# A change to a kernel

A Trainium2 kernel in Tile. Each change is traced through the code before it is run; then its result is given, and at the end why.

## The inputs

From the reference program:

~~~python
D_MODEL = 2048
BATCH = 1
SEQ = 512
DEPTH = 1
CHUNK = 64
PLE_DIM = 256
EPS = 1e-6
ATT_HEAD_DIM = 64
ATT_WIDTH = D_MODEL // 2
ATT_HEADS = ATT_WIDTH // ATT_HEAD_DIM
BAND_CHUNKS = 9
MAX_REL_DIST = 256
GLA_HEADS = 4
GLA_WIDTH = D_MODEL // 2
GLA_DV = GLA_WIDTH // GLA_HEADS
GLA_KEY_WIDTH = GLA_WIDTH // 2
GLA_DK = GLA_KEY_WIDTH // GLA_HEADS
GLA_GATE_RANK = 16
GLA_GATE_TAU = 16.0
MIX_WIDTH = ATT_WIDTH + GLA_WIDTH
IN_SPLITS = (ATT_WIDTH, ATT_WIDTH, ATT_WIDTH,
             GLA_KEY_WIDTH, GLA_KEY_WIDTH,
             GLA_WIDTH, GLA_WIDTH,
             GLA_GATE_RANK)
IN_PROJ_WIDTH = sum(IN_SPLITS)
D_FF = 5632
CONV_WIDTH = 3
kernel_name = "hybrid_chunked_attn_gla_convffn_ple"
_drawn_inputs = setup_inputs
def setup_inputs(seed: int = 0) -> dict:
    key = jax.random.key(seed)
    ks = jax.random.split(key, 20)
    f32 = jnp.float32
    def nrm(k, shape, scale):
        return jax.random.normal(k, shape, f32) * scale
    def gain(k, shape):
        return 1.0 + 0.05 * jax.random.normal(k, shape, f32)
    return {
        "x": nrm(ks[0], (BATCH, SEQ, D_MODEL), 1.0),
        "p": nrm(ks[1], (DEPTH, BATCH, SEQ, PLE_DIM), 1.0),
        "norm_mix_w": gain(ks[2], (DEPTH, D_MODEL)),
        "w_in": nrm(ks[3], (DEPTH, D_MODEL, IN_PROJ_WIDTH), D_MODEL ** -0.5),
        "att_rel_bias": nrm(ks[4], (DEPTH, ATT_HEADS, 2 * MAX_REL_DIST + 1), 0.3),
        "w_gla_gate_up": nrm(ks[5], (DEPTH, GLA_GATE_RANK, GLA_KEY_WIDTH), GLA_GATE_RANK ** -0.5),
        "b_gla_gate": nrm(ks[6], (DEPTH, GLA_KEY_WIDTH), 0.5),
        "gla_norm_w": gain(ks[7], (DEPTH, GLA_DV)),
        "w_out": nrm(ks[8], (DEPTH, MIX_WIDTH, D_MODEL), MIX_WIDTH ** -0.5),
        "norm_ffn_w": gain(ks[9], (DEPTH, D_MODEL)),
        "w_ffn_up": nrm(ks[10], (DEPTH, D_MODEL, 2 * D_FF), D_MODEL ** -0.5),
        "w_ffn_conv": nrm(ks[11], (DEPTH, CONV_WIDTH, 2 * D_FF), CONV_WIDTH ** -0.5),
        "b_ffn_conv": nrm(ks[12], (DEPTH, 2 * D_FF), 0.02),
        "w_ffn_down": nrm(ks[13], (DEPTH, D_FF, D_MODEL), D_FF ** -0.5),
        "norm_ple_w": gain(ks[14], (DEPTH, D_MODEL)),
        "w_ple_gate": nrm(ks[15], (DEPTH, D_MODEL, D_MODEL), D_MODEL ** -0.5),
        "w_ple_proj": nrm(ks[16], (DEPTH, PLE_DIM, D_MODEL), PLE_DIM ** -0.5),
        "final_norm_w": gain(ks[17], (D_MODEL,)),
    }
def setup_inputs(seed=0):
    import zlib
    import numpy as np
    out = dict(_drawn_inputs(seed))
    spreads = {}
    factors = {'gla_norm_w': 2.707, 'b_ffn_conv': 4.21, 'norm_ple_w': 21.289, 'att_rel_bias': 3.219}
    for name, (base, spread) in spreads.items():
        noise = np.random.default_rng([zlib.crc32(name.encode()), seed]).standard_normal(out[name].shape)
        drawn = base * np.exp(spread * noise) if base else spread * noise
        out[name] = __import__('jax').numpy.asarray(drawn.astype(out[name].dtype))
    for name, factor in factors.items():
        out[name] = (out[name] * factor).astype(out[name].dtype)
    return out
~~~

## The kernel

This version passes the check below.

~~~python
from contextlib import ExitStack
import concourse.bass as bass
import concourse.tile as tile
from concourse import mybir
from concourse.masks import make_identity
from concourse._compat import with_exitstack
F32 = mybir.dt.float32
F32R = mybir.dt.float32r
I32 = mybir.dt.int32
AF = mybir.ActivationFunctionType
ALU = mybir.AluOpType
P = 128
T = 512
D = 2048
KD = D // P
CHUNK = 64
NCH = T // CHUNK
TT = T // P
EPS = 1e-6
DFF = 5632
FB = DFF // P
GROUPS = (4, 8, 8, 8, 8, 8)
TAU = 16.0
NEG = -1.0e30
@with_exitstack
def encoder_block(ctx: ExitStack, tc: tile.TileContext, A, out):
    nc = tc.nc
    PSUM = bass.MemoryType.PSUM
    cp = ctx.enter_context(tc.tile_pool(name="const", bufs=1))
    hp = ctx.enter_context(tc.tile_pool(name="h", bufs=1))
    xp = ctx.enter_context(tc.tile_pool(name="x", bufs=1))
    wp = ctx.enter_context(tc.tile_pool(name="w", bufs=3))
    tp = ctx.enter_context(tc.tile_pool(name="tmp", bufs=2))
    pm = ctx.enter_context(tc.tile_pool(name="pm", bufs=4, space=PSUM))
    pa = ctx.enter_context(tc.tile_pool(name="pa", bufs=4, space=PSUM))
    ident = cp.tile([P, P], F32, name="ident")
    make_identity(nc, ident)
    ones = cp.tile([P, P], F32, name="ones")
    nc.gpsimd.memset(ones, 1.0)
    epst = cp.tile([P, 1], F32, name="epst")
    nc.gpsimd.memset(epst, EPS)
    warm = cp.tile([P, 1], F32, name="warm")
    nc.scalar.activation(warm, ones[:, 0:1], AF.Copy)
    pw = pa.tile([P, T], F32, tag="aux", name="pw")
    for _ in range(11):
        nc.tensor.matmul(pw[:, :P], ones, ones, start=True, stop=True)
    acc = cp.tile([P, T], F32, name="acc")
    rb = cp.tile([P, T], F32, name="rb")
    rtok = cp.tile([P, TT], F32, name="rtok")
    def psum_mm(name):
        return pm.tile([P, T], F32, tag="mm", name=name)
    def psum_aux(name):
        return pa.tile([P, T], F32, tag="aux", name=name)
    def wtile(src, name, parts=1, between=None, dst=None):
        n = src.shape[1]
        raw = wp.tile([P, 1024], F32, tag="wr", name=name + "_r")
        if dst is None:
            dst = [wp.tile([P, 1024], F32R, tag=t, name=name + t) for t in ("wh", "wl")]
        hi, lo = dst
        w = n // parts
        for i in range(parts):
            if i and between is not None:
                between()
            c = slice(i * w, (i + 1) * w)
            nc.sync.dma_start(raw[:, c], src[:, c])
            nc.scalar.activation(hi[:, c], raw[:, c], AF.Copy)
            nc.vector.tensor_tensor(lo[:, c], raw[:, c], hi[:, c].bitcast(F32), ALU.subtract)
        return hi, lo
    def mm3(po, whi, wlo, act, start, stop):
        nc.tensor.matmul(po, whi, act[:, 0, :], start=start, stop=False)
        nc.tensor.matmul(po, whi, act[:, 1, :], start=False, stop=False)
        nc.tensor.matmul(po, wlo, act[:, 0, :], start=False, stop=stop)
    def proj(po, srcs, acts, name, order=None):
        nk = len(acts)
        order = list(order or range(nk))
        per = 8
        tiles = {}
        for i, kt in enumerate(order):
            h = kt // per
            if h not in tiles:
                tiles[h] = srcs[h] if isinstance(srcs[h], tuple) else wtile(srcs[h], f"{name}_{h}")
            hi, lo = tiles[h]
            o = (kt % per) * P
            mm3(po, hi[:, o:o + P], lo[:, o:o + P], acts[kt], i == 0, i == nk - 1)
    def split(dst, src):
        nc.scalar.activation(dst[:, 0, :], src, AF.Copy)
        nc.vector.tensor_tensor(dst[:, 1, :], src, dst[:, 0, :].bitcast(F32), ALU.subtract)
    def split_scaled(dst, src, col):
        nc.scalar.activation(dst[:, 0, :], src, AF.Copy, scale=col)
        nc.vector.scalar_tensor_tensor(dst[:, 1, :], src, col, dst[:, 0, :].bitcast(F32), ALU.mult, ALU.subtract)
    def sq_acc(src, first, cl=slice(0, T)):
        if first:
            nc.scalar.activation(acc[:, cl], src, AF.Square)
        else:
            s = tp.tile([P, T], F32, tag="sq", name="sq")[:, cl]
            nc.scalar.activation(s, src, AF.Square)
            nc.vector.tensor_tensor(acc[:, cl], acc[:, cl], s, ALU.add)
    def rstd_tok(parts, n, dst):
        nt = parts[0].shape[1] // P
        ms = psum_aux("ms")
        for t in range(nt):
            for i, sumsq in enumerate(parts):
                nc.tensor.matmul(ms[:, t:t + 1], sumsq[:, t * P:(t + 1) * P], ones[:, 0:1],
                                 start=i == 0, stop=i == len(parts) - 1)
        w = tp.tile([P, 3 * TT], F32, tag="tok", name="tok")
        a, y, t = w[:, 0:nt], w[:, TT:TT + nt], w[:, 2 * TT:2 * TT + nt]
        nc.vector.tensor_scalar(a, ms[:, 0:nt], 1.0 / n, EPS, ALU.mult, ALU.add)
        nc.scalar.activation(y, a, AF.Sqrt)
        nc.vector.reciprocal(y, y)
        nc.vector.tensor_tensor(t, y, y, ALU.mult)
        nc.vector.scalar_tensor_tensor(t, t, -0.5, a, ALU.mult, ALU.mult)
        nc.vector.scalar_tensor_tensor(dst, t, 1.5, y, ALU.add, ALU.mult)
    def rstd_bc(rt):
        nt = rt.shape[1]
        dg = tp.tile([P, T], F32, tag="dg", name="dg", bufs=1)
        for t in range(nt):
            nc.vector.tensor_scalar(dg[:, t * P:(t + 1) * P], ident, rt[:, t:t + 1], None, ALU.mult)
        pb = psum_aux("pb")[:, :nt * P]
        nc.tensor.matmul(pb, ones, dg[:, :nt * P], start=True, stop=True)
        return pb
    def rstd_wide(sumsq, n, dst):
        c = sumsq.shape[1]
        ms = psum_aux("msw")[:, :c]
        nc.tensor.matmul(ms, ones, sumsq, start=True, stop=True)
        nc.scalar.activation(dst, ms, AF.Ln, scale=1.0 / n, bias=epst)
        a = tp.tile([P, T], F32, tag="nwa", name="nwa", bufs=1)[:, :c]
        t = tp.tile([P, T], F32, tag="dg", name="nwt", bufs=1)[:, :c]
        nc.vector.tensor_scalar(a, ms, 1.0 / n, EPS, ALU.mult, ALU.add)
        nc.scalar.activation(dst, dst, AF.Exp, scale=-0.5)
        nc.vector.tensor_tensor(t, dst, dst, ALU.mult)
        nc.vector.scalar_tensor_tensor(t, t, -0.5, a, ALU.mult, ALU.mult)
        nc.vector.scalar_tensor_tensor(dst, t, 1.5, dst, ALU.add, ALU.mult)
    def slot(i, name, dt=F32R):
        return hp.tile([P, 2, T], dt, tag=f"h{i}", name=name)
    def xslot(i, name):
        return xp.tile([P, T], F32, tag=f"x{i}", name=name)
    cols = cp.tile([P, 4 * KD + 6], F32, name="cols")
    nmix, nffn, nple, nfin = (cols[:, i * KD:(i + 1) * KD] for i in range(4))
    bgate = cols[:, 4 * KD:4 * KD + 4]
    gnw = cols[:, 4 * KD + 4:4 * KD + 6]
    h1 = []
    def load_input(kt):
        if kt == 0:
            nc.sync.dma_start(cols, A["cols"])
        xt = xslot(kt, f"x0_{kt}")
        nc.sync.dma_start(xt, A["x"][kt])
        h = slot(kt, f"h1_{kt}")
        split_scaled(h, xt, nmix[:, kt:kt + 1])
        h1.append(h)
        return xt
    def vproj(src, V, start=False):
        for c in range(2):
            ps = [psum_mm(f"v{c}_{t}") for t in range(TT)]
            for kp in range(KD // 2):
                first = start and c == 0
                xs = []
                if first and kp > 0:
                    xs.append(load_input(2 * kp))
                hi, lo = wtile(src[c, kp], f"wv{c}_{kp}", 2 if first and kp < 2 else 1,
                               (lambda: xs.append(load_input(0))) if first and kp == 0 else None)
                if first:
                    xs.append(load_input(2 * kp + 1))
                    sq_acc(xs[0], kp == 0)
                    sq_acc(xs[1], False)
                    if kp == KD // 2 - 1:
                        first_stats()
                for j in range(2):
                    kt = 2 * kp + j
                    wh = hi[:, j * T:(j + 1) * T]
                    wl = lo[:, j * T:(j + 1) * T]
                    for t in range(TT):
                        sl = slice(t * P, (t + 1) * P)
                        nc.tensor.matmul(ps[t], h1[kt][:, 0, sl], wh, start=kt == 0, stop=False)
                        nc.tensor.matmul(ps[t], h1[kt][:, 0, sl], wl, start=False, stop=False)
                        nc.tensor.matmul(ps[t], h1[kt][:, 1, sl], wh, start=False, stop=kt == KD - 1)
            for t in range(TT):
                nc.scalar.activation(V[:, t, c * T:(c + 1) * T], ps[t], AF.Copy, scale=rtok[:, t:t + 1])
    def first_stats():
        rstd_tok([acc], D, rtok)
        nc.scalar.activation(rb, rstd_bc(rtok), AF.Copy)
    onorm = []
    def gate_block(j):
        pr = psum_mm("pr")
        proj(pr, [A["w_blk"][24 + j, i] for i in range(2)], h1, f"wr{j}")
        r = tp.tile([P, T], F32, tag="sq", name="r")
        nc.vector.tensor_tensor(r, pr, rb, ALU.mult)
        nc.scalar.activation(r, r, AF.Silu)
        nc.vector.tensor_tensor(onorm[j], onorm[j], r, ALU.mult)
    with ExitStack() as mix:
        vp = mix.enter_context(tc.tile_pool(name="v", bufs=1))
        with ExitStack() as gctx:
            gp = gctx.enter_context(tc.tile_pool(name="gla", bufs=1))
            reset = gp.tile([P, T], F32, name="reset")
            nc.gpsimd.memset(reset, 1.0)
            nc.gpsimd.memset(reset.rearrange("p (c j) -> p c j", j=CHUNK)[:, :, 0:1], 0.0)
            causal = gp.tile([P, P], I32, name="causal")
            nc.gpsimd.memset(causal, 1)
            nc.gpsimd.affine_select(causal, causal, pattern=[[1, P]], compare_op=ALU.is_ge, fill=0, base=0, channel_multiplier=-1)
            nc.gpsimd.memset(causal[0:64, 64:128], 0)
            attn_t = []
            for i in range(2):
                t = gp.tile([P, T], F32, name=f"attnT{i}")
                nc.gpsimd.memset(t, 0.0)
                attn_t.append(t)
            V = vp.tile([P, TT, 1024], F32, tag="V", name="Vg")
            vproj(A["w_v_g"], V, True)
            up2 = gp.tile([P, T], F32, tag="s2", name="up2")[0:32]
            nc.sync.dma_start(up2, A["gate_up"])
            gl = wp.tile([P, 1024], F32, tag="wr", name="wgate_r")
            nc.sync.dma_start(gl[:, :256], A["w_gate"])
            glh = wp.tile([P, 1024], F32R, tag="wh", name="glh")
            nc.scalar.activation(glh[:, KD * 32:KD * 32 + 96], attn_t[0][:, 0:96], AF.Copy)
            gl3 = gl[:, :256].rearrange("p (k r) -> p k r", r=16)
            g3 = glh[:, :KD * 32].rearrange("p (k r) -> p k r", r=32)
            nc.scalar.activation(g3[:, :, 0:16], gl3, AF.Copy)
            nc.vector.tensor_tensor(g3[:, :, 16:32], gl3, g3[:, :, 0:16].bitcast(F32), ALU.subtract)
            plr = psum_mm("plr")
            for kt in range(KD):
                w = glh[:, kt * 32:kt * 32 + P]
                nc.tensor.matmul(plr, w, h1[kt][:, 0, :], start=kt == 0, stop=False)
                nc.tensor.matmul(plr, w, h1[kt][:, 1, :], start=False, stop=kt == KD - 1)
            lr = gp.tile([P, T], F32, tag="kf", name="lr")[0:32]
            nc.vector.tensor_tensor(lr, plr[0:32, :], rb[0:32, :], ALU.mult)
            def gt(name, tag, bufs=1, cols=T):
                return gp.tile([P, cols], F32, tag=tag, name=name, bufs=bufs)
            log_f = []
            for hd in range(4):
                pz = psum_aux("pz")
                nc.tensor.matmul(pz, up2[:, hd * P:(hd + 1) * P], lr, start=True, stop=True)
                b = bgate[:, hd:hd + 1]
                e = gt("e", "kT")
                nc.scalar.activation(e, pz, AF.Abs, bias=b)
                nc.scalar.activation(e, e, AF.Exp, scale=-1.0)
                nc.scalar.activation(e, e, AF.Ln, bias=1.0)
                m = gt(f"lf{hd}", f"lf{hd}")
                nc.vector.tensor_scalar(m, pz, b, 0.0, ALU.add, ALU.min)
                nc.vector.tensor_tensor(m, m, e, ALU.subtract)
                log_f.append(m)
            def gla_proj(hd):
                cs = gt("cs", "cs")
                nc.vector.tensor_tensor_scan(cs, reset, log_f[hd], 0.0, ALU.mult, ALU.add)
                cs3 = cs.rearrange("p (c j) -> p c j", j=CHUNK)
                last = cs3[:, :, CHUNK - 1:CHUNK]
                eb = gt("eb", "eb", 2)
                nc.scalar.activation(eb, cs, AF.Exp, scale=1.0 / TAU)
                en = gt("en", "en", 2)
                nc.scalar.activation(en, cs, AF.Exp, scale=-1.0 / TAU)
                dd = gt("dd", "dd", 2)
                nc.vector.tensor_tensor(dd.rearrange("p (c j) -> p c j", j=CHUNK), cs3,
                                        last.broadcast_to([P, NCH, CHUNK]), ALU.subtract)
                nc.scalar.activation(dd, dd, AF.Exp, scale=-1.0 / TAU)
                dec = gt("dec", "dec", 2, NCH)
                nc.scalar.activation(dec, last, AF.Exp, scale=1.0 / TAU)
                pk = psum_mm("pk")
                proj(pk, [A["w_blk"][20 + hd, i] for i in range(2)], h1, f"wkg{hd}")
                kf = gt("kf", "kf")
                nc.vector.tensor_tensor(kf, pk, rb, ALU.mult)
                nc.vector.tensor_tensor(en, kf, en, ALU.mult)
                nc.vector.tensor_tensor(dd, kf, dd, ALU.mult)
                pq = psum_mm("pq")
                proj(pq, [A["w_blk"][16 + hd, i] for i in range(2)], h1, f"wqg{hd}")
                qf = gt("qf", "kf")
                nc.vector.scalar_tensor_tensor(qf, pq, float(P) ** -0.5, rb, ALU.mult, ALU.mult)
                nc.vector.tensor_tensor(eb, qf, eb, ALU.mult)
                return eb, en, dd, dec
            def gla_core(hd, eb, en, dd, dec):
                pkt = psum_aux("pkt")
                for t in range(TT):
                    sl = slice(t * P, (t + 1) * P)
                    nc.tensor.transpose(pkt[:, sl], dd[:, sl], ident)
                kT = gt("kT", "kT")
                nc.scalar.activation(kT, pkt, AF.Copy)
                pat = psum_aux("pat")
                for t in range(TT):
                    sl = slice(t * P, (t + 1) * P)
                    nc.tensor.matmul(pat[:, sl], en[:, sl], eb[:, sl], start=True, stop=True)
                at = attn_t[hd % 2]
                nc.vector.copy_predicated(at.rearrange("p (t j) -> p t j", j=P),
                                          causal[:, None, :].broadcast_to([P, TT, P]),
                                          pat.rearrange("p (t j) -> p t j", j=P))
                S = [None] * NCH
                pu = None
                for n in range(NCH - 1):
                    t, r = n // 2, (n % 2) * 64
                    if n % 2 == 0:
                        pu = psum_aux("pu")
                    u = pu[:, (n % 2) * 256:(n % 2) * 256 + 256]
                    nc.tensor.matmul(u, kT[r:r + 64, t * P:(t + 1) * P],
                                     V[r:r + 64, t, hd * 256:(hd + 1) * 256], start=True, stop=True)
                    S[n + 1] = gt(f"S{n + 1}", f"S{n + 1}", 1, 256)
                    if n == 0:
                        nc.vector.tensor_copy(S[1], u)
                    else:
                        nc.vector.scalar_tensor_tensor(S[n + 1], S[n], dec[:, n:n + 1], u, ALU.mult, ALU.add)
                o = []
                s2 = gt("s2", "s2")
                for vb in range(2):
                    po = psum_aux("po")
                    for t in range(TT):
                        sl = slice(t * P, (t + 1) * P)
                        c0 = hd * 256 + vb * P
                        nc.tensor.matmul(po[:, sl], V[:, t, c0:c0 + P], at[:, sl], start=True, stop=False)
                        for n in (2 * t, 2 * t + 1):
                            if n == 0:
                                continue
                            cl = slice(n * CHUNK, (n + 1) * CHUNK)
                            nc.tensor.matmul(po[:, cl], S[n][:, vb * P:(vb + 1) * P], eb[:, cl],
                                             start=False, stop=n == 2 * t + 1)
                    ov = xslot(8 + 2 * hd + vb, f"o{hd}_{vb}")
                    nc.vector.tensor_copy(ov, po)
                    if vb == 0:
                        nc.scalar.activation(s2, ov, AF.Square)
                    else:
                        s3 = tp.tile([P, T], F32, tag="sq", name="s3")
                        nc.scalar.activation(s3, ov, AF.Square)
                        nc.vector.tensor_tensor(s2, s2, s3, ALU.add)
                    o.append(ov)
                rg = gt("rg", "rg")
                rstd_wide(s2, 256, rg)
                for vb in range(2):
                    nc.vector.scalar_tensor_tensor(o[vb], o[vb], gnw[:, vb:vb + 1], rg, ALU.mult, ALU.mult)
                    onorm.append(o[vb])
            st = gla_proj(0)
            for hd in range(1, 4):
                nxt = gla_proj(hd)
                gla_core(hd - 1, *st)
                st = nxt
            gate_block(0)
            gate_block(1)
            gla_core(3, *st)
        Va = vp.tile([P, TT, 1024], F32, tag="V", name="Va")
        ya = []
        with ExitStack() as actx:
            ap = actx.enter_context(tc.tile_pool(name="att", bufs=1))
            def att_q(b):
                pq = psum_mm("pqa")
                proj(pq, [A["w_blk"][b, i] for i in range(2)], h1, f"wqa{b}")
                qf = ap.tile([P, T], F32, tag="qkf", name="qf")
                nc.vector.scalar_tensor_tensor(qf, pq, 0.125, rb, ALU.mult, ALU.mult)
                Q = [ap.tile([P, T], F32R, tag=f"Q{s}", name=f"Q{s}") for s in range(2)]
                for s in range(2):
                    a, z = s * 64, 64 - s * 64
                    nc.scalar.activation(Q[s][a:a + 64], qf[a:a + 64], AF.Copy)
                    nc.vector.tensor_tensor(Q[s][z:z + 64], qf[a:a + 64], Q[s][a:a + 64].bitcast(F32), ALU.subtract)
                return Q
            def att_k(b):
                pk = psum_mm("pka")
                proj(pk, [A["w_blk"][8 + b, i] for i in range(2)], h1, f"wka{b}")
                kf = ap.tile([P, T], F32, tag="qkf", name="kf")
                nc.vector.tensor_tensor(kf, pk, rb, ALU.mult)
                Kh = [ap.tile([P, T], F32R, tag=f"Kh{s}", name=f"Kh{s}") for s in range(2)]
                Kl = [ap.tile([P, T], F32R, tag=f"Kl{s}", name=f"Kl{s}") for s in range(2)]
                for s in range(2):
                    a, z = s * 64, 64 - s * 64
                    nc.scalar.activation(Kh[s][a:a + 64], kf[a:a + 64], AF.Copy)
                    nc.scalar.activation(Kh[s][z:z + 64], kf[a:a + 64], AF.Copy)
                    nc.vector.tensor_tensor(Kl[s][a:a + 64], kf[a:a + 64], Kh[s][a:a + 64].bitcast(F32), ALU.subtract)
                    nc.vector.tensor_tensor(Kl[s][z:z + 64], kf[a:a + 64], Kh[s][a:a + 64].bitcast(F32), ALU.subtract)
                return Kh, Kl
            def att_probs(b, Q, Kh, Kl):
                probs = []
                for s in range(2):
                    E = ap.tile([P, T], F32, tag="E", name="E", bufs=2)
                    nc.sync.dma_start(E, A["bias"][2 * b + s])
                    nc.vector.memset(E[0:64, T - CHUNK:T], NEG)
                    for qt in range(TT):
                        n = P * (qt + 1)
                        nn = max(n, 256)
                        psc = psum_aux("psc")
                        ql = Q[s][:, qt * P:(qt + 1) * P]
                        nc.tensor.matmul(psc[:, :nn], ql, Kh[s][:, :nn], start=True, stop=False)
                        nc.tensor.matmul(psc[:, :nn], ql, Kl[s][:, :nn], start=False, stop=True)
                        sc = ap.tile([P, n], F32, tag=f"sc{s}{qt}", name="sc")
                        mx = ap.tile([P, 4], F32, tag="mx", name="mx", bufs=4)
                        nc.vector.tensor_tensor_reduce(sc, psc[:, :n], E[:, T - n:T], 1.0, -3.0e38,
                                                       ALU.add, ALU.max, mx[:, 0:1])
                        nc.vector.tensor_scalar(mx[:, 1:2], mx[:, 0:1], -1.0, None, ALU.mult)
                        nc.scalar.activation(sc, sc, AF.Exp, bias=mx[:, 1:2], accum_out=mx[:, 2:3])
                        nc.vector.reciprocal(mx[:, 3:4], mx[:, 2:3])
                        nc.vector.tensor_scalar(sc, sc, mx[:, 3:4], None, ALU.mult)
                        probs.append(sc)
                return probs
            def att_transpose(probs):
                PT = []
                for s in range(2):
                    pt = ap.tile([P, TT, T], F32, tag=f"PT{s}", name=f"PT{s}")
                    for qt in range(TT):
                        n = P * (qt + 1)
                        sc = probs[TT * s + qt]
                        ptr = psum_aux("ptr")
                        for kt in range(qt + 1):
                            nc.tensor.transpose(ptr[:, kt * P:(kt + 1) * P], sc[:, kt * P:(kt + 1) * P], ident)
                        nc.scalar.activation(pt[:, 0:qt + 1, qt * P:(qt + 1) * P],
                                             ptr[:, :n].rearrange("p (k q) -> p k q", q=P), AF.Copy)
                    PT.append(pt)
                return PT
            def att_out(b, PT):
                py = psum_aux("py")
                for kt in range(TT):
                    for s in range(2):
                        c0 = (2 * b + s) * 64
                        nc.tensor.matmul(py[s * 64:(s + 1) * 64, kt * P:T], Va[:, kt, c0:c0 + 64], PT[s][:, kt, kt * P:T],
                                         start=kt == 0, stop=kt == TT - 1)
                y = xslot(b, f"ya{b}")
                nc.vector.tensor_copy(y, py)
                ya.append(y)
            vproj(A["w_v_a"], Va)
            probs = None
            for b in range(9):
                if b < 8:
                    Q = att_q(b)
                else:
                    gate_block(2)
                if b > 0:
                    PT = att_transpose(probs)
                if b < 8:
                    Kh, Kl = att_k(b)
                else:
                    gate_block(3)
                if b > 0:
                    att_out(b - 1, PT)
                if b < 8:
                    probs = att_probs(b, Q, Kh, Kl)
    fp = ctx.enter_context(tc.tile_pool(name="ffn", bufs=1))
    def gslot(j, name, dt=F32R):
        return fp.tile([P, 2, T], dt, tag=f"g{j}", name=name)
    ymix = []
    for b in range(8):
        g = gslot(b, f"ya_s{b}")
        split(g, ya[b])
        ymix.append(g)
    for j in range(4, 8):
        gate_block(j)
    for j in range(8):
        h = slot(j, f"yg_s{j}")
        split(h, onorm[j])
        ymix.append(h)
    xr = []
    for kt in range(KD):
        t = xslot(kt, f"x1_{kt}")
        nc.sync.dma_start(t, A["x"][kt])
        xr.append(t)
    h2 = []
    for m in range(KD):
        po = psum_mm("pout")
        order = None if m < KD - 1 else list(range(8, 16)) + list(range(8))
        proj(po, [A["w_out"][m, i] for i in range(2)], ymix, f"wo{m}", order)
        nc.vector.tensor_tensor(xr[m], po, xr[m], ALU.add)
        h = slot((m + 8) % KD, f"h2_{m}")
        split_scaled(h, xr[m], nffn[:, m:m + 1])
        sq_acc(xr[m], m == 0)
        h2.append(h)
    cw = fp.tile([P, 2 * FB, 4], F32, name="cw")
    nc.sync.dma_start(cw, A["conv"])
    upad = []
    for s in range(2):
        for i in range(2):
            u = fp.tile([P, T + 2], F32, name=f"u{s}{i}")
            nc.vector.memset(u[:, 0:2], 0.0)
            upad.append(u)
    h3 = [None] * KD
    f0 = 0
    for gi, ng in enumerate(GROUPS):
        g = []
        for j in range(ng):
            f = f0 + j
            conv = []
            for s in range(2):
                blk = s * FB + f
                pu = psum_mm("pup")
                proj(pu, [A["w_up"][blk, i] for i in range(2)], h2, f"wu{blk}")
                if f == 0 and s == 0:
                    rstd_wide(acc, D, rb)
                u = upad[2 * s + f % 2]
                nc.vector.tensor_tensor(u[:, 2:], pu, rb, ALU.mult)
                c = fp.tile([P, T], F32, tag=f"c{s}", name=f"c{s}", bufs=2)
                nc.scalar.activation(c, u[:, 2:], AF.Identity, scale=cw[:, blk, 2:3], bias=cw[:, blk, 3:4])
                nc.vector.scalar_tensor_tensor(c, u[:, 1:T + 1], cw[:, blk, 1:2], c, ALU.mult, ALU.add)
                nc.vector.scalar_tensor_tensor(c, u[:, 0:T], cw[:, blk, 0:1], c, ALU.mult, ALU.add)
                conv.append(c)
            nc.scalar.activation(conv[0], conv[0], AF.Gelu_apprx_tanh)
            nc.vector.tensor_tensor(conv[1], conv[0], conv[1], ALU.mult)
            gs = gslot(j, f"g{gi}_{j}")
            split(gs, conv[1])
            g.append(gs)
        last = gi == len(GROUPS) - 1
        for m in range(KD):
            po = psum_mm("pdn")
            proj(po, [A[f"w_dn{gi}"][m]], g, f"wd{gi}_{m}")
            nc.vector.tensor_tensor(xr[m], po, xr[m], ALU.add)
            if last:
                h = slot(m, f"h3_{m}")
                split_scaled(h, xr[m], nple[:, m:m + 1])
                sq_acc(xr[m], m == 0)
                h3[m] = h
        f0 += ng
    ps_ = []
    for k in range(2):
        t = fp.tile([P, T], F32, tag="r", name="pT", bufs=2)
        nc.sync.dma_start(t, A["p"][k])
        s = gslot(k, f"pT{k}")
        split(s, t)
        ps_.append(s)
    def ple_mm(m, cl, proj_w, gate_w):
        n = cl.stop - cl.start
        pp = psum_aux("pp")[:, :n]
        for k in range(2):
            c0 = ((m % 4) * 2 + k) * P
            mm3(pp, proj_w[0][:, c0:c0 + P], proj_w[1][:, c0:c0 + P], ps_[k][:, :, cl], k == 0, k == 1)
        pg = psum_mm("pg")[:, :n]
        proj(pg, gate_w, [h[:, :, cl] for h in h3], f"wpg{m}")
        return pp, pg
    def ple_add(m, cl, pp, pg):
        n = cl.stop - cl.start
        s = fp.tile([P, T], F32, tag="c0", name="sg", bufs=2)[:, :n]
        nc.vector.tensor_tensor(s, pg, rb[:, cl], ALU.mult)
        nc.scalar.activation(s, s, AF.Sigmoid)
        nc.vector.tensor_tensor(s, pp, s, ALU.mult)
        nc.vector.tensor_tensor(xr[m][:, cl], xr[m][:, cl], s, ALU.add)
    def gate_src(m):
        return [A["w_ple_gate"][m, i] for i in range(2)]
    full = slice(0, T)
    lo_half, hi_half = slice(0, T // 2), slice(T // 2, T)
    for m in range(KD - 2):
        if m % 4 == 0:
            dst = None
            if m == KD - 4:
                dst = [gslot(6 + i, f"wpp_{i}").rearrange("p a t -> p (a t)") for i in range(2)]
            pw_ = wtile(A["w_ple_proj"][m // 4], f"wpp{m}", dst=dst)
        pp, pg = ple_mm(m, full, pw_, gate_src(m))
        if m == 0:
            rstd_wide(acc, D, rb)
        ple_add(m, full, pp, pg)
        sq_acc(xr[m], m == 0)
    kept = []
    for m in (KD - 2, KD - 1):
        tiles = []
        for i in range(2):
            dst = None
            if m == KD - 2:
                dst = [gslot(2 + 2 * i + j, f"wpg_{i}{j}").rearrange("p a t -> p (a t)") for j in range(2)]
            tiles.append(wtile(A["w_ple_gate"][m, i], f"wpg{m}_{i}", dst=dst))
        kept.append(tiles)
        ple_add(m, lo_half, *ple_mm(m, lo_half, pw_, tiles))
        sq_acc(xr[m][:, lo_half], False, lo_half)
    def rms_tokens(parts, name):
        rt = tp.tile([P, TT], F32, tag="rt", name="rt")[:, :2]
        rstd_tok(parts, D, rt)
        pb = rstd_bc(rt)
        rf = fp.tile([P, T], F32, tag="r", name=name, bufs=2)[:, :T // 2]
        nc.scalar.activation(rf, pb, AF.Copy)
        return pb, rf
    def finish(cl, pb, rf, slots):
        for m4 in range(4):
            o = slots(m4)
            for i in range(4):
                m = 4 * m4 + i
                if i == 3:
                    nc.gpsimd.tensor_scalar(xr[m][:, cl], xr[m][:, cl], nfin[:, m:m + 1], None, ALU.mult)
                    nc.gpsimd.tensor_tensor(o[:, i, :], xr[m][:, cl], rf, ALU.mult)
                else:
                    nc.vector.scalar_tensor_tensor(o[:, i, :], xr[m][:, cl], nfin[:, m:m + 1], pb, ALU.mult, ALU.mult)
            nc.sync.dma_start(out[4 * m4:4 * m4 + 4, :, cl].rearrange("m p t -> p m t"), o)
    pb0, rf0 = rms_tokens([acc[:, lo_half]], "rf0")
    ple_add(KD - 2, hi_half, *ple_mm(KD - 2, hi_half, pw_, kept[0]))
    sq_acc(xr[KD - 2][:, hi_half], False, hi_half)
    ple_add(KD - 1, hi_half, *ple_mm(KD - 1, hi_half, pw_, kept[1]))
    sq = tp.tile([P, T], F32, tag="sq", name="sq")[:, hi_half]
    nc.scalar.activation(sq, xr[KD - 1][:, hi_half], AF.Square)
    pb1, rf1 = rms_tokens([acc[:, hi_half], sq], "rf1")
    out_t = [fp.tile([P, 4, T // 2], F32, name=f"out{i}") for i in range(2)]
    finish(lo_half, rf0, rf0, lambda m4: out_t[m4 % 2])
    finish(hi_half, pb1, rf1, lambda m4: gslot(2 + m4, f"fin{m4}", F32).rearrange("p a (b t) -> p (a b) t", t=T // 2))
def _blocks(w):
    import numpy as np
    k, m = w.shape
    return np.ascontiguousarray(w.reshape(k // 1024, 8, P, m // P, P).transpose(3, 0, 2, 1, 4).reshape(m // P, k // 1024, P, 1024))
def _vblocks(w):
    import numpy as np
    return np.ascontiguousarray(w.reshape(KD // 2, 2, P, 2, T).transpose(3, 0, 2, 1, 4).reshape(2, KD // 2, P, 1024))
def _layout(x, p, norm_mix_w, w_in, att_rel_bias, w_gla_gate_up, b_gla_gate, gla_norm_w,
            w_out, norm_ffn_w, w_ffn_up, w_ffn_conv, b_ffn_conv, w_ffn_down,
            norm_ple_w, w_ple_gate, w_ple_proj, final_norm_w):
    import numpy as np
    c = np.ascontiguousarray
    cols = lambda v: c(v.reshape(-1, P).T)
    wi = w_in[0]
    a = {
        "x": c(x[0].T).reshape(KD, P, T),
        "p": c(p[0, 0].T).reshape(2, P, T),
        "cols": c(np.concatenate([cols(v) for v in (norm_mix_w[0], norm_ffn_w[0], norm_ple_w[0], final_norm_w,
                                                    b_gla_gate[0], gla_norm_w[0])], axis=1)),
        "gate_up": np.concatenate([w_gla_gate_up[0], w_gla_gate_up[0]], axis=0),
        "w_blk": _blocks(np.concatenate([wi[:, 0:2048], wi[:, 3072:4096], wi[:, 5120:6144]], axis=1)),
        "w_v_a": _vblocks(wi[:, 2048:3072]),
        "w_v_g": _vblocks(wi[:, 4096:5120]),
        "w_gate": c(wi[:, 6144:6160].reshape(KD, P, 16).transpose(1, 0, 2).reshape(P, KD * 16)),
        "w_out": _blocks(w_out[0]),
        "w_up": _blocks(w_ffn_up[0]),
        "conv": c(np.concatenate([w_ffn_conv[0], b_ffn_conv[0][None]], axis=0).reshape(4, 2 * FB, P).transpose(2, 1, 0)),
        "w_ple_gate": _blocks(w_ple_gate[0]),
        "w_ple_proj": c(w_ple_proj[0].reshape(2, P, 4, 4, P).transpose(2, 1, 3, 0, 4).reshape(4, P, 1024)),
    }
    f0 = 0
    for gi, ng in enumerate(GROUPS):
        wd = w_ffn_down[0][f0 * P:(f0 + ng) * P]
        a[f"w_dn{gi}"] = c(wd.reshape(ng, P, KD, P).transpose(2, 1, 0, 3).reshape(KD, P, ng * P))
        f0 += ng
    pos = np.arange(P)[:, None] + (T - P) - np.arange(T)[None, :]
    a["bias"] = c(att_rel_bias[0][:, np.clip(pos, -256, 256) + 256])
    return a
def kernel(**inputs):
    import numpy as np
    import concourse.bacc as bacc
    from concourse.bass_utils import run_bass_kernel_spmd
    arrays = _layout(**{k: np.asarray(v) for k, v in inputs.items()})
    nc = bacc.Bacc("TRN2", target_bir_lowering=False, num_devices=1)
    A = {}
    for n, a in arrays.items():
        A[n] = nc.dram_tensor("in_" + n, a.shape, mybir.dt.from_np(a.dtype), kind="ExternalInput").ap()
    out = nc.dram_tensor("out_0", (KD, P, T), F32, kind="ExternalOutput").ap()
    with tile.TileContext(nc) as tc:
        encoder_block(tc, A, out)
    r = run_bass_kernel_spmd(nc, [{"in_" + n: a for n, a in arrays.items()}], core_ids=[0])
    y = r.results[0]["out_0"]
    return np.ascontiguousarray(y.reshape(D, T).T).reshape(1, T, D)
~~~

## The check

Each version is built for the chip and then run in the instruction-level simulator with its race detector on. The run must end, and the outputs must be finite and agree with the reference within bounds. A version can fail by a data race, a semaphore race, a deadlock, NaN or inf, wrong values, a read of memory that it has not written, or a refusal by the build. The simulator fills memory that was never written with NaN and refuses most reads of bytes that still belong to an earlier tile. Tile gives a tile its slot at its first write; tiles of one tag take their slots in the order in which the code first writes them, while other ready work may be reordered; a deadlock over slots is found when the kernel is built.

## Change 1, to the kernel above

~~~diff
--- before.py
+++ after.py
@@ -568,8 +568,8 @@
     sq = tp.tile([P, T], F32, tag="sq", name="sq")[:, hi_half]
     nc.scalar.activation(sq, xr[KD - 1][:, hi_half], AF.Square)
     pb1, rf1 = rms_tokens([acc[:, hi_half], sq], "rf1")
-    out_t = [fp.tile([P, 4, T // 2], F32, name=f"out{i}") for i in range(2)]
-    finish(lo_half, rf0, rf0, lambda m4: out_t[m4 % 2])
+    finish(lo_half, rf0, rf0,
+           lambda m4: wp.tile([P, 1024], F32, tag="wr", name=f"out{m4}").rearrange("p (b t) -> p b t", t=T // 2))
     finish(hi_half, pb1, rf1, lambda m4: gslot(2 + m4, f"fin{m4}", F32).rearrange("p a (b t) -> p (a b) t", t=T // 2))
 def _blocks(w):
     import numpy as np
~~~

### Trace

1. The diff has one hunk, in two parts.
   - It removes `out_t`, two fp tiles of [128, 4, 256] F32 that served all four trips of `finish(lo_half, ...)`.
   - It adds a lambda that makes a fresh `wp.tile([P, 1024], F32, tag="wr", name=f"out{m4}")` per trip, viewed as `p b t` with t = 256. Tag `wr` lives in pool `w`, with `bufs=3`.
   - `finish` itself, the `rms_tokens` calls and `finish(hi_half, ...)` are untouched.

2. Shape and space. 1024 = 4 × 256, so `o` is [128, 4, 256] and `o[:, i, :]` is [128, 256]. The operand `xr[m][:, cl]` is [128, 256] for `slice(0, 256)`, and `rf0` is cut to `[:, :T // 2]`, also 256 wide. The DMA destination `out[4 * m4:4 * m4 + 4, :, cl].rearrange("m p t -> p m t")` is [128, 4, 256], matching. Each tile takes 4096 bytes per partition, exactly the `raw` tile's size, so `wr` does not grow, while pool `ffn` loses 8192 bytes. Space closes.

3. Engine legality. Is anything new refused on Pool or in the DMA? `o` is F32 in SBUF, as it was. The two gpsimd instructions at i == 3 read `xr`, `nfin` and `rf`. For the low half both arguments are `rf0`, the SBUF copy made by `nc.scalar.activation(rf, pb, AF.Copy)`. The Trainium skill's PSUM page bars GpSimd and DMA from PSUM; neither touches it here. The store is F32 to F32 on sync, hence no cast. Closed.

4. Who held the `wr` slots before? Every `wtile` call allocates `raw` under this tag, plus `gl` once. The last ones come from the `kept` loop: wpg14_0, wpg14_1, wpg15_0, wpg15_1, all `_r`. Does a later matmul still need a raw tile? `wtile` returns `hi, lo`; only `nc.scalar.activation(hi[:, c], raw[:, c], AF.Copy)` and the subtract into `lo` read `raw`. For m = 14 the pair lives in g2 to g5, and for m = 15 in `wh`/`wl`. The hi-half `ple_mm` calls therefore read `kept`, never `wr`. An output tile cannot destroy weights still wanted.

5. Slots by hand. Call the slots holding the last three raw tiles a (wpg14_1), b (wpg15_0) and c (wpg15_1).
   - out0 takes a after its two readers finish; out1 takes b; out2 takes c.
   - out3 needs out0's release, meaning the end of the m4 = 0 DMA.
   Could that wait form a cycle? The DMA of out0 needs the writes of m = 0..3, which need `rf0`, `nfin` and `xr[0..3]`; none needs out3. Releases of the raw tiles need a Copy and a subtract into `wh`/`wl` or g tiles whose users precede `finish` in the code. No `wtile` call follows, so no weight load waits behind an output. No deadlock appears.

6. Order of first writes. Could out0 be written ahead of a raw tile through reordering and starve it? Tiles of one tag are first written in code order, so all raw loads precede out0. Within a trip, the gpsimd write of column 3 might be issued before the vector writes; it would then be that tile's first write, with the same slot and disjoint columns 768 to 1023.

7. Coverage before the store. i = 0, 1, 2 are written by vector and i = 3 by gpsimd, covering columns 0 to 1023. The store reads all of them and Tile orders it after both engines. For m4 = 0, 1 and 3 the same m = 4·m4 + i pattern holds; the last trip writes m = 12..15 and column 3 from `xr[15]`. No unwritten byte is read.

8. Reuse race on a slot. out3 overwrites out0 while its store might be reading. Previously one handle was rewritten and ordered by WAR; now the release of out0 depends on all accessors, DMA included. The DMA page says data is settled only at the full semaphore count, which is what Tile's dependence on the store waits for. Closed. Each trip calls `slots(m4)` once, so all four writes and the store share a single tile.

9. The high half. `gslot(2 + m4, ...)` uses g2 to g5, holding kept[0], whose last reader is the hi-half `ple_mm(KD - 2, ...)`, earlier in the code. The low-half stores no longer touch the ffn pool, so nothing there changes. `finish(lo_half)` still follows the hi-half work in the code; in-place writes at `xr[3]`, `xr[7]` and so on cover columns 0 to 255 only.

10. Weighing. The arithmetic is unchanged and only the staging memory moved. The riskiest new access is out3's first write over out0's slot, closed by the release that waits on the out0 store; next is out0 over a raw tile, closed by `return hi, lo`. No fault was found, so the forecast is a pass.

Verdict before the run: it passes the check (chance of passing: 95 in 100).

### Result

The version passed the check.

## Why change 1 passed

A near version was refused by the build:

~~~text
ValueError: Not enough space for pool "ffn" with 65.5 kb per partition, max_allocated=0 in MemoryType.SB. There was 62.28125 kb per partition left
  Pool allocated at kernel.py:424
  line 623, in kernel: encoder_block(tc, A, out)
~~~

From that version to this one:

~~~diff
--- before.py
+++ after.py
@@ -569,6 +569,6 @@
     nc.scalar.activation(sq, xr[KD - 1][:, hi_half], AF.Square)
     pb1, rf1 = rms_tokens([acc[:, hi_half], sq], "rf1")
-    out_t = [fp.tile([P, 4, T // 2], F32, name=f"out{i}") for i in range(3)]
-    finish(lo_half, rf0, rf0, lambda m4: out_t[m4 % 3])
+    finish(lo_half, rf0, rf0,
+           lambda m4: wp.tile([P, 1024], F32, tag="wr", name=f"out{m4}").rearrange("p (b t) -> p b t", t=T // 2))
     finish(hi_half, pb1, rf1, lambda m4: gslot(2 + m4, f"fin{m4}", F32).rearrange("p a (b t) -> p (a b) t", t=T // 2))
 def _blocks(w):
~~~

The easiest place to break was memory: low-half outputs need staging, and pool `ffn` is nearly full. The near version's three `out_t` tiles are 3 × 4096 bytes, and the build refused: `ffn` needed 65.5 kb with 62.28125 kb left. Without those 12 kb the pool is 53.5 kb; with the passing kernel's two tiles it is 61.5 kb, so the third tile broke it. This version takes its tiles from `wp` under tag `wr`, whose tiles are already [P, 1024] F32 with `bufs=3`, so `w` does not grow. The rule is the build's space limit, from the message.

Reusing `wr` is sound by the code. `wtile` ends in `return hi, lo`; only its Copy and subtract read `raw`. The kept weights of m = 14 are in g2 to g5 and those of m = 15 in `wh`/`wl`, so no later matmul reads a `wr` slot. No `wtile` call follows `finish(lo_half, ...)`. out3 reuses out0's slot, whose release waits for all its accessors, the store included, and that store depends on nothing of out3. `slots(m4)` is called once per trip, so the four writes and the store share one tile.

The trace in hindsight. The forecast was right. Steps 4 and 5 decided it: raw tiles die inside `wtile`, and out3 waits only on out0's store. Step 2 was enough on space: `wr` does not grow and `ffn` loses 8192 bytes, 61.5 kb to 53.5 kb by the near message. The pass settles, for the simulator, the doubts of step 5 (slot deadlock), step 6 (first-write order) and step 8 (slot reuse against the store). Chip behaviour is not run. No step rested on left-out lines; step 8 rests on Tile's release depending on all accessors.

To carry over. When staging tiles move into another pool's tag, check that their size does not exceed that tag's slot, that the earlier tiles' last readers come before the reuse, and that the last trip's slot wait does not depend on its own tile.
